# A change to a kernel

A Trainium2 kernel in Tile. Each change is traced through the code before it is run; then its result is given, and at the end why.

## The inputs

From the reference program:

~~~python
D_MODEL = 1024
BATCH = 1
SEQ = 512
DEPTH = 2
GRID_W = 64
CTX_LEN = 256
N_MIXERS = 3
Q_BLOCK = 128
ROPE_THETA = 10000.0
NORM_EPS = 1e-6
N_MOD = 6
MLA_HEADS = 8
MLA_Q_LORA = 512
MLA_KV_LORA = 256
MLA_NOPE = 128
MLA_ROPE = 64
MLA_V = 128
CONV_WIDTH = 3
CONV_DIM = D_MODEL
GQA_HEADS = 16
GQA_KV_HEADS = 8
GQA_HEAD_DIM = 128
MOE_GROUPS = 4
MOE_EXPERTS_PER_GROUP = 8
MOE_EXPERTS = MOE_GROUPS * MOE_EXPERTS_PER_GROUP
MOE_TOP_K = 2
MOE_FF = 512
MOE_BLOCK = 128
kernel_name = "hybrid_mla_conv_gqa_hier_moe_dit"
~~~

The reference program's inputs, by name, type and shape:

~~~text
x: float32 [1, 512, 1024]
c: float32 [1, 1024]
ctx: float32 [1, 256, 1024]
c_ctx: float32 [1024]
w_mod: float32 [2, 1024, 6144]
b_mod: float32 [2, 6144]
norm_mix_g: float32 [2, 1024]
norm_ffn_g: float32 [2, 1024]
mla_w_dq: float32 [1, 1024, 512]
mla_g_q: float32 [1, 512]
mla_w_uq: float32 [1, 512, 1536]
mla_w_dkv: float32 [1, 1024, 320]
mla_g_kv: float32 [1, 256]
mla_w_ukv: float32 [1, 256, 2048]
mla_w_o: float32 [1, 1024, 1024]
conv_w_in: float32 [1, 1024, 3072]
conv_w: float32 [1, 3, 1024]
conv_w_out: float32 [1, 1024, 1024]
gqa_w_qkv: float32 [0, 1024, 4096]
gqa_q_norm_g: float32 [0, 128]
gqa_k_norm_g: float32 [0, 128]
gqa_w_o: float32 [0, 2048, 1024]
moe_w_group: float32 [2, 1024, 4]
moe_b_group: float32 [2, 4]
moe_w_expert: float32 [2, 1024, 32]
moe_b_expert: float32 [2, 32]
moe_w_gate: float32 [2, 32, 1024, 512]
moe_w_up: float32 [2, 32, 1024, 512]
moe_w_down: float32 [2, 32, 512, 1024]
final_norm_g: float32 [1024]
~~~

## The kernel

This version passes the check below. Parts that the changes do not touch are left out, as marked.

~~~python
from contextlib import ExitStack
import numpy as np
import concourse.bass as bass
import concourse.tile as tile
from concourse import mybir
from concourse._compat import with_exitstack
F32 = mybir.dt.float32
F32R = mybir.dt.float32r
BF16 = mybir.dt.bfloat16
I32 = mybir.dt.int32
AF = mybir.ActivationFunctionType
ALU = mybir.AluOpType
AX = mybir.AxisListType.X
PSUM = bass.MemoryType.PSUM
P = 128
D = 1024
SEQ = 512
CTX = 256
NKEY = CTX + SEQ
DEPTH = 2
GRID_W = 64
HEADS = 8
ROPE = 64
NOPE = 128
QL = 512
KVL = 256
EXPERTS = 32
GROUPS = 4
PER = 8
FF = 512
SLOTS = 64
EPS = 1e-6
THETA = 10000.0
TILE = 2048
NTAB = 5
C_ID = 0
C_IOTA = C_ID + P
C_PIDX = C_IOTA + SEQ
C_TIDX = C_PIDX + 1
C_I8 = C_TIDX + 4
C_KEEP = C_I8 + PER
C_TRI = C_KEEP
C_COST = C_TRI + P
C_SINT = C_COST + 128
C_START = C_SINT + 128
C_COSQ = C_START
C_SINQ = C_COSQ + SEQ
C_PERM = C_SINQ + SEQ
C_ALL = C_PERM + P
# ... lines 50 to 74 left out
def backbone(ctx: ExitStack, tc: tile.TileContext, A, out):
    nc = tc.nc
    sync, act, dve, pool, pe = nc.sync, nc.scalar, nc.vector, nc.gpsimd, nc.tensor
    keep = ctx.enter_context(tc.tile_pool(name="keep", bufs=1))
    xq = ctx.enter_context(tc.tile_pool(name="xq", bufs=2))
    oz = ctx.enter_context(tc.tile_pool(name="oz", bufs=4))
    ws = ctx.enter_context(tc.tile_pool(name="ws", bufs=6))
    def wblk(name, dt=F32):
        return ws.tile([P, TILE], dt, tag="w", name=name)
    def ozblk(name, dt=F32R):
        return oz.tile([P, TILE], dt, tag="oz", name=name)
    def xblk(name, dt=F32):
        return xq.tile([P, TILE], dt, tag="x", name=name)
    def split(hi, lo, src, lo_engine=dve):
        act.copy(hi, src)
        lo_engine.tensor_sub(lo, src, hi.bitcast(F32))
    def mm3(o, ah, al, bh, bl, first, last):
        pe.matmul(o, ah, bh, start=first, stop=False)
        pe.matmul(o, ah, bl, start=False, stop=False)
        pe.matmul(o, al, bh, start=False, stop=last)
    st_kv = ExitStack()
    kv = st_kv.enter_context(tc.tile_pool(name="kv", bufs=1))
    st_c = ExitStack()
    cp_ = st_c.enter_context(tc.tile_pool(name="start", bufs=1))
    craw = cp_.tile([P, 2, 8], F32, name="craw")
    act.dma_start(craw[:, 0, :], A["c"][0].rearrange("(p j) -> p j", p=P))
    act.dma_start(craw[:, 1, :], A["c_ctx"].rearrange("(p j) -> p j", p=P))
    cond = cp_.tile([P, 8, 32], F32, name="cond")
# ... lines 103 to 105 left out
    lat = keep.tile([P, 8], F32, name="lat")
    dve.tensor_copy(lat, cond[:, :, 0])
    bcol, gcol = {}, {}
    def load_columns(l, pool_, eng):
        bcol[l] = pool_.tile([P, 6, 8], F32, name=f"bcol{l}{pool_.name}")
        gcol[l] = pool_.tile([P, 2, 8], F32, name=f"gcol{l}{pool_.name}")
        eng.dma_start(bcol[l], A["b_mod"][l].rearrange("(v p j) -> p v j", v=6, p=P))
        eng.dma_start(gcol[l][:, 0], A["norm_mix_g"][l].rearrange("(p j) -> p j", p=P))
        eng.dma_start(gcol[l][:, 1], A["norm_ffn_g"][l].rearrange("(p j) -> p j", p=P))
    def load_x(name, after_first=lambda: None):
        b = [xblk(f"{name}{i}") for i in range(2)]
        xs = [b[t // 2][:, t % 2 * D:(t % 2 + 1) * D] for t in range(4)]
        for t in range(4):
            sync.dma_start(xs[t], A["x"][0, t * P:(t + 1) * P])
            if t == 0:
                after_first()
        return xs
    kc = keep.tile([P, C_KEEP], F32, name="kc")
# ... lines 124 to 127 left out
    ones = keep.tile([P, P], F32, name="ones")
    dve.memset(ones, 1.0)
    nrm = keep.tile([P, 32], F32, name="nrm")
    cw = keep.tile([P, 3, 8], F32, name="cw")
    ones_b = keep.tile([P, P], BF16, name="ones_b")
    dve.memset(ones_b, 1.0)
    tri_b = keep.tile([P, P], BF16, name="tri_b")
    mcol = keep.tile([P, DEPTH, 6, 2, 8], F32, name="mcol")
    R = keep.tile([P, 4, EXPERTS, NTAB], BF16, name="R")
    posm = keep.tile([P, 4, EXPERTS], F32, name="posm")
    novi = keep.tile([1, EXPERTS], I32, name="novi")
    def mod_load(l, g, j, blk):
        wt = blk(f"wm{l}{g}{j}", F32)
        sync.dma_start(wt, A["w_mod"][l].rearrange("(p j) f -> p j f", j=8)[:, j, g * TILE:(g + 1) * TILE])
        return wt.rearrange("k (v p h q) -> k v h p q", v=2, p=P, h=2)
    def mod_product(mps, mv, j, first, last):
        for i in range(4):
            pe.matmul(mps[32 * i:32 * i + 32, :], cond[:, j, :], mv[:, i // 2, i % 2],
                      start=first, stop=last, tile_position=(0, 32 * i))
    def mod_finish(psum, macc, l, g):
        nr = 2 if (l, g) == (0, 0) else 1
        tps = psum.tile([P, 4, P], F32, tag="s1", name=f"mtp{l}{g}")
# ... lines 150 to 159 left out
    def mod_gain(l, v, nr):
        if v in (1, 4):
            for r in range(nr):
                c = mcol[:, l, v, r, :]
                dve.scalar_tensor_tensor(c, c, 1.0, gcol[l][:, 0 if v == 1 else 1, :], op0=ALU.add, op1=ALU.mult)
    def mod_steps(psum, wacc, l, v, h, blk, by_pool):
        mv = {}
        def load(n):
            mv[n] = blk(f"wm{l}{v}{h}{n}").rearrange("p (j f) -> p j f", j=4)
            sync.dma_start(mv[n], A["w_mod"][l].rearrange("(p j) f -> p j f", j=8)[
                :, 4 * n:4 * n + 4, v * D + h * 512:v * D + (h + 1) * 512])
        def step(j):
            w, c = mv[j // 4][:, j % 4], lat[:, j:j + 1]
            if j == 0:
                act.activation(wacc, w, AF.Identity, scale=c)
            elif by_pool:
                if j % 2:
                    dve.tensor_scalar_mul(w, w, c)
                else:
                    act.activation(w, w, AF.Identity, scale=c)
                pool.tensor_add(wacc, wacc, w)
            else:
                dve.scalar_tensor_tensor(wacc, w, c, wacc, op0=ALU.mult, op1=ALU.add)
        def finish():
            ps = psum.tile([P, 8], F32, tag="s1", name=f"mps{l}{v}{h}")
            wv = wacc.rearrange("k (p j) -> k p j", j=8)
            hs = slice(64 * h, 64 * h + 64)
            for j in range(8):
                pe.matmul(ps[hs, j:j + 1], wv[:, :, j], ones[:, :1], start=True, stop=True, tile_position=(0, 64 * h))
            dve.tensor_add(mcol[hs, l, v, 0, :], ps[hs], bcol[l][hs, v, :])
            if h:
                mod_gain(l, v, 1)
        return load, step, finish
    def diag_rows(diag, col):
        dve.tensor_mul(diag.rearrange("k (p j) -> k p j", j=8),
                       ident.unsqueeze(2).to_broadcast([P, P, 8]),
                       col.unsqueeze(1).to_broadcast([P, P, 8]))
    def rstd_of(sp, ss, n, dim, name, within=None):
        if within is None:
            v, s, r, t = (sp.tile([P, n], F32, tag=f"r{k}{n}", bufs=4 if k == "r" else 2, name=name + k) for k in "vsrt")
# ... lines 200 to 207 left out
        dve.tensor_mul(r, r, t)
        return r
    def sq_sum(dst, src, width, junk):
        act.activation(junk[:, :width], src, AF.Square, accum_out=dst)
    def norms(srcs, junk):
        r = []
        def start():
            act.activation(nrm[:, 31:], ones[:, :1], AF.Sqrt)
        def root(i):
            n, at = (3, 1)[i], 15 * i
            v = rstd_of(None, nrm[:, at:at + n], n, D, "", nrm[:, at + n:])
            r.extend(v[:, k:k + 1] for k in range(n))
        def step(i):
            at = 15 * (i // 3) + i % 3
            sq_sum(nrm[:, at:at + 1], srcs[i], D, junk(i))
            if i == 2:
                root(0)
        return r, start, step, lambda: root(1)
    def transposed(tp, src):
        v = src.rearrange("t (p j) -> t j p", j=8)
        for j in range(8):
            pe.transpose(tp[j // 4][:, j % 4, :], v[:, j, :], ident)
    gates = {(l, e, i): None for l in range(DEPTH) for e in range(EXPERTS) for i in range(4)}
    downs = {}
    def load_gates(l, n, blk):
        e, h, w = n // 4, n % 4 // 2, ("moe_w_gate", "moe_w_up")[n % 2]
        if e < EXPERTS:
            b = blk(f"gu{l}_{n}", F32).rearrange("p (j f) -> p j f", j=4)
            sync.dma_start(b, A[w][l, e].rearrange("(p j) f -> p j f", j=8)[:, 4 * h:4 * h + 4, :])
            gates[l, e, n % 4] = b
    def load_down(l, e):
        if e < EXPERTS:
            downs[l, e] = []
            for h in range(2):
                b = wblk(f"d{l}_{e}_{h}").rearrange("p (q f) -> p q f", q=2)
                sync.dma_start(b, A["moe_w_down"][l, e][256 * h:256 * h + 256].rearrange("(q p) f -> p q f", q=2))
                downs[l, e].append(b)
# ... lines 245 to 247 left out
        def load():
            for kh in range(2):
                raw = rawblk(f"wo{nm}{dh}{kh}")
                sync.dma_start(raw.rearrange("p (k f) -> p k f", k=4),
                               wv[:, 4 * kh:4 * kh + 4, dh * 512:(dh + 1) * 512])
                raws.append(raw)
        def make(kh, k):
            if k == 0:
                hi.append(blk(f"woh{nm}{dh}{kh}", F32R))
                lo.append(blk(f"wol{nm}{dh}{kh}", F32R))
            s = slice(k * 512, (k + 1) * 512)
            split(hi[kh][:, s], lo[kh][:, s], raws[kh][:, s], pool if k % 2 else dve)
# ... lines 260 to 263 left out
    def out_projection(psum, sp, l, hi, lo, halves, x, big, within, per_tile):
# ... lines 265 to 269 left out
        for dh in range(2):
            wh, wl = halves[dh]
            for t in range(4):
                ps = psum.tile([P, 512], F32, tag="s1", name=f"op{l}{dh}{t}")
                for k in range(8):
                    s = slice(k % 4 * 512, (k % 4 + 1) * 512)
                    mm3(ps, hi(k)[:, t * P:(t + 1) * P], lo(k)[:, t * P:(t + 1) * P],
                        wh[k // 4][:, s], wl[k // 4][:, s], k == 0, k == 7)
                    if k == 7:
                        within(dh, t)
                if n == 0:
                    for h in range(2):
                        gps = psum.tile([P, 512], F32, tag="s1", name=f"g1ps{l}{h}")
                        pe.matmul(gps, ones, diag[:, h * 512:(h + 1) * 512], start=True, stop=True)
                        act.copy(g1[:, h * 512:(h + 1) * 512], gps)
                tmp = opt[:, n % 4]
                n += 1
                dve.tensor_mul(tmp, ps, g1[:, dh * 512:(dh + 1) * 512])
                xs = x[t][:, dh * 512:(dh + 1) * 512]
                dve.tensor_add(xs, xs, tmp)
                per_tile(dh, t)
    def router_parts(psum, sp, l, x, big):
        NL = GROUPS + EXPERTS
        wr = sp.tile([P, 8, NL], F32, tag="wr", name=f"wr{l}")
        sync.dma_start(wr[:, :, :GROUPS], A["moe_w_group"][l].rearrange("(p j) f -> p j f", j=8))
        sync.dma_start(wr[:, :, GROUPS:], A["moe_w_expert"][l].rearrange("(p j) f -> p j f", j=8))
        bias = sp.tile([P, NL], F32, tag="bge", name=f"bge{l}")
        sync.dma_start(bias[:, :GROUPS], A["moe_b_group"][l].partition_broadcast(P))
        sync.dma_start(bias[:, GROUPS:], A["moe_b_expert"][l].partition_broadcast(P))
        lg = sp.tile([P, 4, NL], F32, tag="lg", name=f"lg{l}")
        shr = sp.tile([P, NL], F32, tag="shr", name=f"shr{l}")
        rs_ = sp.tile([P, 4, 8], F32, tag="rs", name=f"rs{l}")
        hold = {}
        tb = big(f"rtmp{l}")
        dve.memset(tb[:, :1], 0.0)
        fparts = [big(f"fp{l}{i}", BF16).rearrange("p (w f) -> p w f", w=4) for i in range(3)]
        def part(t, w):
            return (fparts[t][:, w] if t < 3 else fparts[w][:, 3]).rearrange("k (j p) -> k j p", j=8)
        def weights():
            ps = psum.tile([P, NL], F32, tag="s1", name=f"shp{l}")
            for j in range(8):
                pe.matmul(ps[:NL, 0:1], wr[:, j, :], mcol[:, l, 3, 0, j:j + 1], start=j == 0, stop=j == 7)
            dg = sp.tile([P, NL], F32, tag="shd", name=f"shd{l}")
            act.copy(dg[:NL, 0:1], ps[:NL, 0:1])
            dve.tensor_scalar_mul(dg[:NL], ident[:NL, :NL], dg[:NL, 0:1])
            for j in range(8):
                dve.tensor_scalar_mul(wr[:, j, :], wr[:, j, :], mcol[:, l, 4, 0, j:j + 1])
            hold["dg"] = dg
        def shifts():
            dg = hold["dg"]
            ps = psum.tile([P, NL], F32, tag="s1", name=f"shb{l}")
            pe.matmul(ps, ones[:NL, :], dg[:NL], start=True, stop=True)
            act.copy(shr, ps)
        def square(t):
            if t == 0:
                hold["xn"] = big(f"xn{l}").rearrange("p (b f) -> p b f", b=2)
                hold["fT"] = big(f"fT{l}").rearrange("p (b j t) -> p b j t", b=2, j=8)
            sq_sum(rs_[:, t, 0:1], x[t], D, tb[:, D:])
        def root(t):
            hold["r", t] = rstd_of(None, rs_[:, t, 0:1], 1, D, "", rs_[:, t, 1:])
        def scaled(t):
            dve.tensor_scalar_mul(hold["xn"][:, t % 2], x[t], hold["r", t])
        def parts_of(t, w):
            v = hold["xn"][:, t % 2].rearrange("k (p j) -> k j p", j=8)
            act.copy(part(t, w), v)
            if w < 2:
                pool.tensor_sub(v, v, part(t, w))
        def turn(t):
            hold[t] = [psum.tile([P, 4, P], F32, tag="s1", name=f"ftp{l}{t}{h}") for h in range(2)]
            transposed(hold[t], x[t])
        def turned(t):
            tp, fT = hold[t], hold["fT"][:, t % 2]
            act.copy(fT[:, :4], tp[0])
            dve.tensor_copy(fT[:, 4:], tp[1])
        def logits(t):
            fT = hold["fT"][:, t % 2]
            ps = psum.tile([P, P], F32, tag="s1", name=f"lgp{l}{t}")
            for j in range(8):
                pe.matmul(ps[:NL], wr[:, j, :], fT[:, j, :], start=j == 0, stop=j == 7)
            lT = sp.tile([P, P], F32, tag="lT", bufs=2, name=f"lT{l}{t}")
            act.copy(lT[:NL], ps[:NL])
            pt = hold["pt", t] = psum.tile([P, NL], F32, tag="s1", name=f"lgt{l}{t}")
            pe.transpose(pt, lT[:NL], ident[:NL, :NL])
        def logits_out(t):
            dve.scalar_tensor_tensor(lg[:, t, :], hold["pt", t], hold["r", t], shr, op0=ALU.mult, op1=ALU.add)
        def keep_clock(n):
            ps = psum.tile([P, 512], F32, tag="s1", name=f"idle{l}{n}")
            for i in range(n):
                pe.matmul(ps, ones_b, fparts[0][:, 0, :512], start=True, stop=True)
        def exp_tables():
            act.activation(nrm[:, 31:], ones[:, :1], AF.Exp)
        def route():
            at = [0]
            def new(*shape):
                n = int(np.prod(shape))
                v = tb[:, at[0]:at[0] + n]
                at[0] += n
                if len(shape) == 2:
                    v = v.rearrange("p (a b) -> p a b", b=shape[1])
                elif len(shape) == 3:
                    v = v.rearrange("p (a b c) -> p a b c", b=shape[1], c=shape[2])
                return v
            def wide(v, w):
                return v.unsqueeze(2).to_broadcast([P, v.shape[1], w])
            def parts2(v):
                return (v[:, :4 * GROUPS].rearrange("p (t g) -> p t g", g=GROUPS),
                        v[:, 4 * GROUPS:].rearrange("p (t e) -> p t e", e=PER))
            def tiled(v):
                return v[:, :, :GROUPS], v[:, :, GROUPS:].rearrange("p t (g e) -> p t g e", g=GROUPS)
            m = [new(4), new(4 * GROUPS)]
            rs = new(4 + 4 * GROUPS)
            rsum = [rs[:, :4], rs[:, 4:]]
            prob, sc = new(4 * NL), new(4 * NL)
            (gp, ep), (gs, es), lgs = parts2(prob), parts2(sc), tiled(lg)
            gq, gh, gk = new(4, GROUPS), new(4, GROUPS), new(4)
            q, o, k = new(4 * GROUPS, PER), [new(4 * GROUPS, PER), new(4 * GROUPS, PER)], m[1]
            ie = i8.unsqueeze(1).to_broadcast([P, 4 * GROUPS, PER])
            ig = i8[:, :GROUPS].unsqueeze(1).to_broadcast([P, 4, GROUPS])
            def deep(v):
                return v.rearrange("p (t g) e -> p t g e", g=GROUPS)
            def each(f, *vs):
                for i in range(2):
                    f(i, (GROUPS, PER)[i], *[v[i] for v in vs])
            keep_clock(34)
            dve.tensor_reduce(m[0], lgs[0], axis=AX, op=ALU.max)
            dve.tensor_reduce(m[1].rearrange("p (t g) -> p t g", g=GROUPS), lgs[1], axis=AX, op=ALU.max)
            dve.tensor_sub(gp, lgs[0], wide(m[0], GROUPS))
            dve.tensor_sub(deep(ep), lgs[1], deep(wide(m[1], PER)))
            act.activation(prob, prob, AF.Exp)
            parts_of(2, 2)
            parts_of(3, 1)
            parts_of(3, 2)
            pr = (gp, ep)
            each(lambda i, w, p: dve.tensor_reduce(rsum[i], p, axis=AX, op=ALU.add), pr)
            dve.reciprocal(rs, rs)
            each(lambda i, w, p: dve.tensor_mul(p, p, wide(rsum[i], w)), pr)
            bt = bias.unsqueeze(1).to_broadcast([P, 4, NL])
            dve.tensor_add(gs, gp, bt[:, :, :GROUPS])
            dve.tensor_add(es.rearrange("p (t g) e -> p t (g e)", g=GROUPS), ep.rearrange("p (t g) e -> p t (g e)", g=GROUPS),
                           bt[:, :, GROUPS:])
            dve.tensor_reduce(m[0], gs, axis=AX, op=ALU.max)
            dve.tensor_reduce(m[1], es, axis=AX, op=ALU.max)
# ... lines 412 to 419 left out
            dve.tensor_mul(gq, gp, gh)
            dve.scalar_tensor_tensor(es, o[0], -1e30, es, op0=ALU.mult, op1=ALU.add)
            dve.tensor_reduce(m[1], es, axis=AX, op=ALU.max)
            dve.tensor_tensor(q, es, wide(m[1], PER), op=ALU.is_lt)
            dve.scalar_tensor_tensor(q, q, 100.0, ie, op0=ALU.mult, op1=ALU.add)
            dve.tensor_reduce(k, q, axis=AX, op=ALU.min)
            dve.tensor_tensor(o[1], ie, wide(k, PER), op=ALU.is_equal)
            dve.tensor_add(q, o[0], o[1])
            asg = sp.tile([P, 4, EXPERTS], BF16, tag="asg", name=f"asg{l}")
            ghe = gh.unsqueeze(3).to_broadcast([P, 4, GROUPS, PER])
            dve.tensor_mul(asg.rearrange("p t (g e) -> p t g e", g=GROUPS), deep(q), ghe)
            pp = psum.tile([P, 4, EXPERTS], F32, tag="s1", name=f"pp{l}")
            for t in range(4):
                for u in range(t + 1):
                    pe.matmul(pp[:, t, :], tri_b if u == t else ones_b, asg[:, u, :], start=u == 0, stop=u == t)
            cp = psum.tile([1, EXPERTS], F32, tag="s1", name=f"cp{l}")
            for u in range(4):
                pe.matmul(cp, ones_b[:, :1], asg[:, u, :], start=u == 0, stop=u == 3)
            keep_clock(10)
            dve.tensor_reduce(gk, gq, axis=AX, op=ALU.add)
            w = [new(4, GROUPS), new(4, GROUPS)]
            for i in range(2):
                dve.tensor_mul(q, ep, o[i])
                dve.tensor_reduce(w[i].rearrange("p t g -> p (t g)"), q, axis=AX, op=ALU.add)
            p1 = new(4, EXPERTS)
            dve.scalar_tensor_tensor(p1, pp, 1.0, asg, op0=ALU.add, op1=ALU.mult)
            dve.tensor_scalar_add(posm, p1, -1.0)
            cs = new(EXPERTS)[:1]
            act.copy(cs, cp)
            def rest():
                ws_ = new(4, GROUPS)
                dve.tensor_add(ws_, w[0], w[1])
                dve.reciprocal(ws_, ws_)
                dve.tensor_mul(ws_, ws_, gh)
                dve.tensor_mul(ws_, ws_, wide(gk, GROUPS))
                for i in range(2):
                    dve.tensor_mul(w[i], w[i], ws_)
# ... lines 457 to 466 left out
                dve.tensor_scalar(th[:, :1], th[:, :1], 0.0, float(SLOTS // 2), op0=ALU.mult, op1=ALU.add)
                dve.tensor_tensor(cmp, cs.unsqueeze(2).to_broadcast([1, EXPERTS, PER]),
                                  th.unsqueeze(1).to_broadcast([1, EXPERTS, PER]), op=ALU.is_gt)
                dve.tensor_reduce(cs, cmp, axis=AX, op=ALU.add)
                dve.tensor_copy(novi, cs)
# ... lines 472 to 474 left out
    def moe(l, x, big, part, weights, start, step, ahead=lambda i: None):
        with ExitStack() as st:
            psum = st.enter_context(tc.tile_pool(name=f"mps{l}", bufs=1, space=PSUM))
            mp = st.enter_context(tc.tile_pool(name=f"mp{l}", bufs=1))
            tA, tB = ozblk(f"mA{l}", F32), ozblk(f"mB{l}", F32)
            xTs = [tA[:, i * 1024:(i + 1) * 1024].rearrange("p (j s) -> p j s", j=8) for i in range(2)]
            yst = mp.tile([P, 2, 512], F32R, name=f"yst{l}")
            ohs = mp.tile([P, 512], F32R, name=f"ohs{l}")
# ... lines 483 to 486 left out
            tab = mp.tile([P, EXPERTS + 1, 2], F32, name=f"tab{l}")
            tabh = mp.tile([P, EXPERTS, 2], F32, name=f"tabh{l}")
            sel = mp.tile([P, 2], F32, name=f"sel{l}")
            NB = 2
            def wgt(name, dt):
                return ozblk(name, dt) if int(name.split("_")[1]) % 11 > 8 else big(name, dt)
            def onehot(pos, first, nb, tag):
                pt = mp.tile([P, 4, nb, SLOTS], BF16, tag=f"pt{nb}", bufs=nb, name=f"pt{l}_{tag}")
                dve.tensor_tensor(pt, pos.unsqueeze(3).to_broadcast([P, 4, nb, SLOTS]),
                                  iota[:, first:first + SLOTS].unsqueeze(1).unsqueeze(1).to_broadcast([P, 4, nb, SLOTS]),
                                  op=ALU.is_equal)
                return pt
            def table(pt, r, nb, c0, tag):
                tb = psum.tile([P, nb, NTAB], F32, tag="xt", name=f"tb{l}_{tag}")
                for i in range(nb):
                    for t in range(4):
                        for h in range(2):
                            pe.matmul(tb[64 * h:64 * h + 64, i, :], pt[:, t, i, :], r[:, t, i, :],
                                      start=t == 0, stop=t == 3, tile_position=(0, 64 * h))
                cc = slice(c0, c0 + nb)
                dve.tensor_reduce(tab[:, cc, 0], tb[:, :, 0:2], axis=AX, op=ALU.add)
                dve.tensor_scalar_add(tab[:, cc, 0], tab[:, cc, 0], 4096.0)
                dve.tensor_reduce(tab[:, cc, 1], tb[:, :, 2:5], axis=AX, op=ALU.add)
            def fetch(pt, dst, js, tag, evac=True, bank="xt"):
                xt = psum.tile([P, len(js), NB * SLOTS], F32, tag=bank, name=f"xt{l}_{tag}_{js[0]}")
# ... lines 512 to 516 left out
                def out_():
                    for j in js:
                        act.activation(dst[:, j, :], xt[:, j - js[0], :], AF.Identity,
                                       bias=mcol[:, l, 3, 0, j:j + 1], scale=mcol[:, l, 4, 0, j:j + 1])
# ... lines 521 to 523 left out
            def gate_up(xT, e, n, gu, between, sl=sl):
                c = FF * n // P
                for j in range(8):
                    for s in range(2):
                        w = gates[l, e, j // 4 * 2 + s]
                        for h in range(P // n):
                            pe.matmul(gu[n * h:n * h + n, s, :], xT[:, j, :n], w[:, j % 4, c * h:c * h + c],
                                      start=j == 0 and s == 0, stop=j == 7 and s == 1, tile_position=(0, n * h))
                    if j in between:
                        between[j]()
                act.activation(sl[:, :c], gu[:, 0, :], AF.Silu)
                dve.tensor_mul(sl[:, :c], sl[:, :c], gu[:, 1, :])
            def h_T(n, tag, sl=sl, hT=hT):
                c = FF * n // P
                tp = psum.tile([P, 256], F32, tag="ht", name=f"htp{l}_{tag}")[:, :c]
                for q in range(c // P):
                    pe.transpose(tp[:, q * P:(q + 1) * P], sl[:, q * P:(q + 1) * P], ident)
                act.copy(hT[:, :c], tp)
            def down(e, n, y, hT=hT):
                d = downs[l, e]
                for i in range(2):
                    for k in ((i, i + 2) if n == SLOTS else (i,)):
                        for h in range(2):
                            for u in (range(1) if n == SLOTS else range(2)):
                                at = 64 * h + n * u
                                s = k % 2 * P + k // 2 * 64 if n == SLOTS else n * (2 * u + k)
                                r = k // 2 if n == SLOTS else u
                                pe.matmul(y[at:at + n, :], hT[:, s:s + n], d[r][:, k % 2, 512 * h:512 * h + 512],
                                          start=k == 0, stop=k == (3 if n == SLOTS else 1), tile_position=(0, at))
            def weighted(y, tw, onehots=True, lo_engine=pool):
                dve.scalar_tensor_tensor(ys, y, tw[:, 1:2], g2, op0=ALU.mult, op1=ALU.mult)
                y0, y1 = yst[:, 0], yst[:, 1]
                act.copy(y0[:64], ys[:64])
                act.copy(y1[64:], ys[64:])
                if onehots:
                    dve.tensor_scalar(ohs, iota, tw[:, 0:1], None, op0=ALU.is_equal)
                lo_engine.tensor_sub(y0[64:], ys[:64], y0[:64].bitcast(F32))
                lo_engine.tensor_sub(y1[:64], ys[64:], y1[64:].bitcast(F32))
            def combine(ns, tag):
                for n in ns:
                    t, h = n // 2, n % 2
                    cps = psum.tile([P, 512], F32, tag="c", bufs=3, name=f"c{l}_{tag}_{n}")
                    pe.matmul(cps, ohs[:, t * P:(t + 1) * P], yst[:, h], start=True, stop=True)
                    xs = x[t][:, 512 * h:512 * h + 512]
                    dve.tensor_add(xs, xs, cps)
            def block(e, pos, first, tag):
                pt = onehot(pos, first, 1, tag)
                xr = psum.tile([P, 512], F32, tag="xt", name=f"xr{l}_{tag}")
# ... lines 572 to 578 left out
                tx = psum.tile([P, 4, 2, SLOTS], F32, tag="ht", name=f"tx{l}_{tag}")
# ... lines 580 to 587 left out
                for q in range(2):
                    c = slice(q * P, (q + 1) * P)
                    gu = psum.tile([P, 2, P], F32, tag="o" if q == 0 else "c", bufs=1 if q == 0 else 3, name=f"gu{l}_{tag}{q}")
# ... lines 591 to 599 left out
                y = psum.tile([P, 512], F32, tag="ht", name=f"y{l}_{tag}")
                dve.tensor_scalar(ohs, iota, tab[:, EXPERTS, 0:1], None, op0=ALU.is_equal)
                for q in range(2):
                    c = slice(q * P, (q + 1) * P)
                    tp = psum.tile([P, P], F32, tag="xt", name=f"htp{l}_{tag}{q}")
# ... lines 605 to 620 left out
                for q, c in enumerate(cs):
                    for t in range(4):
                        cps = psum.tile([P, 2, 256], F32, tag="c", bufs=3, name=f"c{l}_{tag}_{t}{q}")
                        for h in range(2):
                            pe.matmul(cps[:, h], ohs[:, t * P:(t + 1) * P], yst[:, h, c], start=True, stop=True)
                        xs = x[t].rearrange("k (h f) -> k h f", h=2)[:, :, c]
                        dve.tensor_add(xs, xs, cps)
            def further(e, nv):
                with tc.If(nv > 2):
                    block(e, posm[:, :, e:e + 1], 2 * SLOTS, f"p{e}")
                    with tc.If(nv > 3):
                        po = mp.tile([P, 4, 1], F32, tag="po", name=f"po{l}_{e}")
                        dve.tensor_scalar_add(po, posm[:, :, e:e + 1], -float(2 * SLOTS))
                        with tc.For_i(3, nv, 1):
                            dve.tensor_scalar_add(po, po, -float(SLOTS))
                            block(e, po, 0, f"q{e}")
            pts = {}
            def tables(b):
                es = slice(b * NB, (b + 1) * NB)
                pts[b] = onehot(posm[:, :, es], 0, NB, f"b{b}")
                def rest(n=0):
                    table(pts[b], R[:, :, es, :], NB, b * NB, f"b{b}n{n}")
                    for g in range(4):
                        dve.tensor_copy(tabh[32 * g:32 * g + 32, es], tab[64 * (g // 2):64 * (g // 2) + 32, es])
                return rest
# ... lines 646 to 654 left out
            def first(n):
                rest(n)
                rest1(n)
                gps = psum.tile([P, 512], F32, tag="c", bufs=3, name=f"g2ps{l}n{n}")
                for h in range(2):
                    pe.matmul(gps[64 * h:64 * h + 64, :], ones[:, :64], diag[:, h * 512:(h + 1) * 512],
                              start=True, stop=True, tile_position=(0, 64 * h))
                act.copy(g2, gps)
            def expert(e, n, y):
# ... lines 664 to 673 left out
                gu = psum.tile([P, 2, 256], F32, tag="gu", name=f"gu{l}_{e}_{n}")[:, :, :FF * n // P]
# ... lines 675 to 684 left out
            def expert2(e, y):
# ... lines 686 to 690 left out
                def next_(js):
                    if more:
                        fetch(pts[b + 1], xTs[(b + 1) % 2], js, f"b{b + 1}o{e}")
                next_(range(j0, j0 + 2))
                for h, bank in enumerate(("o", "ht")):
                    xt = psum.tile([P, 4, SLOTS], F32, tag=bank, name=f"xo{l}_{e}{h}")
# ... lines 697 to 713 left out
                gate_up(xTo, e, SLOTS, psum.tile([P, 2, 256], F32, tag="gu", name=f"guo{l}_{e}"), between, slo)
                dve.tensor_scalar(ohs, iota, tab[:, EXPERTS, 0:1], None, op0=ALU.is_equal)
                yo = psum.tile([P, 512], F32, tag="xt", name=f"yo{l}_{e}")
                def down_o():
                    down(e, SLOTS, yo, hTo)
                    weighted(yo, tab[:, EXPERTS], False)
                between = {1: lambda: h_T(SLOTS, f"{e}o", slo, hTo), 3: down_o,
                           6: lambda: combine(range(3), f"{e}o"), 7: lambda: combine(range(3, 6), f"{e}o")}
                gate_up(xTs[b % 2][:, :, SLOTS * i:SLOTS * i + SLOTS], e, SLOTS,
                        psum.tile([P, 2, 256], F32, tag="o", name=f"gup{l}_{e}"), between)
# ... lines 724 to 727 left out
            for e in range(EXPERTS):
                b = e // NB
                nv = nc.values_load(novi[0:1, e:e + 1], min_val=0, max_val=SEQ // SLOTS)
                y = psum.tile([P, 512], F32, tag="y", name=f"y{l}_{e}")
                with tc.If(nv > 1) as large:
                    expert2(e, y)
                    further(e, nv)
                with large.Else():
                    with tc.If(nv > 0) as many:
                        expert(e, SLOTS, y)
                    with many.Else():
                        expert(e, SLOTS // 2, y)
                if e % 2 and b + 2 < EXPERTS // NB:
                    tables(b + 2)()
                weighted(y, sel, True, dve if e == EXPERTS - 1 else pool)
                if e == EXPERTS - 1:
                    start()
                    ahead(2)
                    for t in range(4):
                        combine((2 * t, 2 * t + 1), e)
                        if t:
                            step(t - 1)
                    step(3)
                for n in range(4 * e + 11, 4 * e + 15):
                    load_gates(l, n, wgt)
                load_down(l, e + 3)
                if EXPERTS - 3 <= e < EXPERTS - 1:
                    ahead(e - EXPERTS + 3)
    QW = NOPE + ROPE
    KW = KVL + ROPE
    scale = float(QW ** -0.5)
    st_ps = ExitStack()
    psum_ = st_ps.enter_context(tc.tile_pool(name="ps0", bufs=1, space=PSUM))
    class _PS:
        def __init__(self, p, n2, n1):
            self.p, self.n = p, {"s2": n2, "s1": n1}
        def tile(self, shape, dt, tag, name):
            return self.p.tile(shape, dt, tag=tag, name=name, bufs=self.n[tag])
    ps0 = _PS(psum_, 1, 6)
    ckT = [kv.tile([P, 2, NKEY], F32R, name=f"ckT{i}") for i in range(2)]
    kA = kv.tile([P, NKEY], F32R, name="kA")
    kB = kv.tile([P, NKEY], F32R, name="kB")
    kq = kv.tile([P, C_ALL - C_START], F32, name="kq")
    rq = kv.tile([P, 2, 4], F32, name="rq")
    cqT = [xblk(f"cqT{i}", F32R).rearrange("p (j t) -> p j t", j=4) for i in range(2)]
    raws, uq, ukv = {}, {}, {}
    def load_pair(hp):
        a, b = wblk(f"wu{hp}")[:, :8 * QW], wblk(f"wk{hp}")[:, :1024]
        sync.dma_start(a.rearrange("p (j f) -> p j f", j=4),
                       A["mla_w_uq"][0].rearrange("(j p) f -> p j f", p=P)[:, :, hp * 2 * QW:(hp + 1) * 2 * QW])
        sync.dma_start(b.rearrange("p (j f) -> p j f", j=2),
                       A["mla_w_ukv"][0].rearrange("(j p) f -> p j f", p=P)[:, :, hp * 512:(hp + 1) * 512])
        raws[hp] = (a, b)
    def split_q(hp):
        a = raws[hp][0]
        uH, uL = wblk(f"uH{hp}", F32R)[:, :8 * QW], wblk(f"uL{hp}", F32R)[:, :8 * QW]
        av = a.rearrange("p (j h c) -> p j h c", j=4, h=2)
        uH, uL = (x.rearrange("p (j g c) -> p j g c", j=4, g=3) for x in (uH, uL))
        for j in range(4):
            split(uH[:, j, 2, :].rearrange("p (h c) -> p h c", h=2), uL[:, j, 2, :].rearrange("p (h c) -> p h c", h=2),
                  av[:, j, :, NOPE:], dve)
            split(uH[:, j, 0:2, :], uL[:, j, 0:2, :], av[:, j, :, :NOPE], pool)
        uq[hp] = (uH, uL)
    def split_kv(hp):
        b = raws[hp][1]
        kvS = wblk(f"kvS{hp}", F32R)
        for j in range(2):
            s = slice(j * 512, (j + 1) * 512)
            split(kvS[:, s], kvS[:, 1024 + j * 512:1024 + (j + 1) * 512], b[:, s], dve)
        ukv[hp] = kvS.rearrange("p (w j h s c) -> p w j h s c", w=2, j=2, h=2, s=2)
    with st_c:
# ... lines 799 to 803 left out
        gq = sp.tile([P, 4], F32, name="gq")
# ... lines 805 to 819 left out
        ks = sp.tile([P, C_START - C_KEEP], F32, name="ks")
        sync.dma_start(ks, A["consts"][:, C_KEEP:C_START])
        sync.dma_start(kq, A["consts"][:, C_START:])
        gkv = sp.tile([P, KVL], F32, name="gkv")
        sync.dma_start(gkv, A["mla_g_kv"][0].partition_broadcast(P))
        def eblk(name, dt=F32R):
            return sp.tile([P, TILE], dt, tag="e", bufs=4, name=name)
        xTl = sp.tile([P, 8, SEQ], F32, name="xTl")
        xTc = eblk("xTc", F32).rearrange("p (j t) -> p j t", j=8)
        junk = sp.tile([P, D], F32, name="junk")
        dve.tensor_copy(R[:, :, :, 0], kc[:, C_PIDX:C_PIDX + 1].unsqueeze(1).to_broadcast([P, 4, EXPERTS]))
        dve.tensor_copy(R[:, :, :, 1], kc[:, C_TIDX:C_TIDX + 4].unsqueeze(2).to_broadcast([P, 4, EXPERTS]))
        xsrc = x0 + [cx[:, 0], cx[:, 1]]
        xss, xr, xtp = [], [], []
        def x_square(i):
            xss.append(sp.tile([P, 1], F32, tag="xss", bufs=4, name=f"xss{i}"))
            sq_sum(xss[i], xsrc[i], D, junk)
        def x_root(i):
            xr.append(rstd_of(sp, xss[i], 1, D, f"xr{i}"))
        def x_turn(i):
            v = xsrc[i].rearrange("t (p j) -> t j p", j=8)
            xtp.append([ps0.tile([P, 4, P], F32, tag="s1", name=f"xtp{i}{h}") for h in range(2)])
            for j in range(8):
                pe.transpose(xtp[i][j // 4][:, j % 4, :], v[:, j, :], ident)
        def x_turned(i):
            for h, eng in ((0, act.copy), (1, dve.tensor_copy)):
                dst = xTl[:, :, i * P:(i + 1) * P] if i < 4 else xTc[:, :, (i - 4) * P:(i - 3) * P]
                eng(dst[:, 4 * h:4 * h + 4], xtp[i][h])
# ... lines 848 to 860 left out
        mps = ps0.tile([P, 512], F32, tag="s1", name="mps00")
        macc = sp.tile([P, P, 4], F32, name="macc")
# ... lines 863 to 877 left out
        def mod_x(raw, r, j):
            dve.tensor_scalar(raw, raw, mcol[:, 0, 1, r, j:j + 1], mcol[:, 0, 0, r, j:j + 1], op0=ALU.mult, op1=ALU.add)
        def split_wk(j):
            split(wkS[j // 3][:, 0, j % 3], wkS[j // 3][:, 1, j % 3], wdkv[j // 4][:, j % 4], pool)
        def split_wq(j):
            if j % 2 == 0:
                wqS.append(eblk(f"wqS{j // 2}").rearrange("p (w j f) -> p w j f", w=2, j=2))
            split(wqS[j // 2][:, 0, j % 2], wqS[j // 2][:, 1, j % 2], wdq[j // 4][:, j % 4], pool)
        ckv = [ps0.tile([P, 512], F32, tag="s1", name=f"ckv{t}")[:, :KW] for t in range(2)]
        def ckv_mm(t, j):
            if t < 2:
                a, b = aHc[:, j, t * P:(t + 1) * P], aLc[:, j, t * P:(t + 1) * P]
            else:
                u = slice((t - 2) * P, (t - 1) * P)
                a, b = aHl[j // 4][:, j % 4, u], aLl[j // 4][:, j % 4, u]
            mm3(ckv[t], a, b, wkS[j // 3][:, 0, j % 3], wkS[j // 3][:, 1, j % 3], j == 0, j == 7)
        kpe = sp.tile([P, 6, 2, ROPE], F32, name="kpe")
        ckn = {}
        def ckv_norm(ts_):
            ss = sp.tile([P, 2], F32, tag="ss2", bufs=2, name=f"ckss{ts_[0]}")
            for i, t in enumerate(ts_):
                ckn[t] = sp.tile([P, KVL], F32, tag="cn", bufs=4, name=f"ckn{t}")
                sq_sum(ss[:, i:i + 1], ckv[t][:, :KVL], KVL, ckn[t])
            r = rstd_of(sp, ss, 2, KVL, f"ckr{ts_[0]}")
            for i, t in enumerate(ts_):
                dve.scalar_tensor_tensor(ckn[t], ckv[t][:, :KVL], r[:, i:i + 1], gkv, op0=ALU.mult, op1=ALU.mult)
            for t in ts_:
                k_rope(t, ckv[t])
        def k_rope(t, o):
# ... lines 907 to 909 left out
            else:
# ... lines 911 to 914 left out
                tm = sp.tile([P, 4, 2, 16], F32, tag="ktm", bufs=2, name=f"ktm{t}")
# ... lines 916 to 923 left out
        def ckv_T(t):
            tp = ps0.tile([P, 2, 2 * P], F32, tag="s1", name=f"cktp{t}")
            for i in range(2):
                for j in range(2):
                    pe.transpose(tp[:, j, i * P:(i + 1) * P], ckn[t + i][:, j * P:(j + 1) * P], ident)
            ts_ = slice(t * P, (t + 2) * P)
            return ckT[0][:, :, ts_], ckT[1][:, :, ts_], tp
# ... lines 931 to 942 left out
        lat2 = ps0.tile([P, 2, 512], F32, tag="s2", name="ckvl")
        ckv += [lat2[:, i, :KW] for i in range(2)]
        ckv += [ps0.tile([P, 512], F32, tag="s1", name=f"ckv{t}")[:, :KW] for t in (4, 5)]
        cq = [ps0.tile([P, 512], F32, tag="s1", name=f"cq{m}") for m in range(4)]
        def cq_mm(m, j):
            ms = slice(m * P, (m + 1) * P)
            mm3(cq[m], wqS[j // 2][:, 0, j % 2, ms], wqS[j // 2][:, 1, j % 2, ms],
                aHl[j // 4][:, j % 4, :], aLl[j // 4][:, j % 4, :], j == 0, j == 7)
        sqq = [sp.tile([P, SEQ], F32, tag="sqq", bufs=4, name=f"sqq{m}") for m in range(4)]
        def cq_evac(m):
            act.activation(cqT[0][:, m, :], cq[m], AF.Identity, scale=gq[:, m:m + 1])
            act.activation(sqq[m], cq[m], AF.Square)
            dve.scalar_tensor_tensor(cqT[1][:, m, :], cq[m], gq[:, m:m + 1], cqT[0][:, m, :].bitcast(F32),
                                     op0=ALU.mult, op1=ALU.subtract)
            if m:
                dve.tensor_add(sqq[0], sqq[0], sqq[m])
# ... lines 959 to 990 left out
        kps = ps0.tile([P, D], F32, tag="s2", name="kps")
# ... lines 992 to 997 left out
        rps = ps0.tile([P, 4], F32, tag="s1", name="rps")
        for t in range(4):
            pe.matmul(rps[:, t:t + 1], sqq[0][:, t * P:(t + 1) * P], ones[:, :1], start=True, stop=True)
        r = rstd_of(sp, rps, 4, QL, "cqr")
        act.activation(nrm[:, 31:], ones[:, :1], AF.Exp)
        for i in range(2):
            dve.tensor_scalar(rq[:, i], r, scale * (1 - 2 * i), 0.0, op0=ALU.mult, op1=ALU.add)
    with tc.tile_pool(name="att", bufs=1) as sp:
        cosq = kq[:, C_COSQ - C_START:C_COSQ - C_START + SEQ]
        sinq = kq[:, C_SINQ - C_START:C_SINQ - C_START + SEQ]
        permr = sp.tile([P, P], F32R, name="permr")
        wacc = sp.tile([P, 512], F32, name="wacc")
# ... lines 1010 to 1012 left out
        def q_nope(h):
            uH, uL = uq[h // 2]
            ps = ps0.tile([P, SEQ], F32, tag="s1", name=f"q{h}")
            for j in range(4):
                mm3(ps, uH[:, j, h % 2, :], uL[:, j, h % 2, :], cqT[0][:, j, :], cqT[1][:, j, :], j == 0, j == 3)
            qn[h] = sp.tile([P, 2, SEQ], F32R, tag="qn", bufs=2, name=f"qn{h}")
            split(qn[h][:, 0], qn[h][:, 1], ps)
        def q_rope(hp):
            uH, uL = uq[hp]
            ps = ps0.tile([P, SEQ], F32, tag="s1", name=f"qrp{hp}")
            for j in range(4):
                mm3(ps, uH[:, j, 2, :], uL[:, j, 2, :],
                    cqT[0][:, j, :], cqT[1][:, j, :], j == 0, j == 3)
            rr = sp.tile([P, 2, SEQ], F32R, tag="rr", name=f"rr{hp}")
            split(rr[:, 0], rr[:, 1], ps)
            rot = sp.tile([P, 2, SEQ], F32, tag="rot", name=f"rot{hp}")
            dve.tensor_mul(rot[:, 0], ps, cosq)
            return rr, rot
        def q_swap(hp, rr, rot):
            sw = ps0.tile([P, SEQ], F32, tag="s1", name=f"sw{hp}")
            pe.matmul(sw, permr, rr[:, 0], start=True, stop=False)
            pe.matmul(sw, permr, rr[:, 1], start=False, stop=True)
            dve.tensor_mul(rot[:, 1], sw, sinq)
            rt = rot[:, 0]
            dve.tensor_add(rt, rt, rot[:, 1])
            q = sp.tile([P, 3, SEQ], F32R, tag="qr", bufs=2, name=f"qr{hp}")
# ... lines 1039 to 1045 left out
        def values(hp, n):
            kvS = ukv[hp]
            if n == 0:
                for h in range(2):
                    vS[2 * hp + h] = sp.tile([P, 2, 6, P], F32R, tag="v", bufs=3, name=f"v{hp}{h}")
            ps = ps0.tile([P, 2, 2, P], F32, tag="s1", name=f"v{hp}_{n}")
            for i in range(2):
                tt = slice((2 * n + i) * P, (2 * n + i + 1) * P)
                for j in range(2):
                    mm3(ps[:, i], ckT[0][:, j, tt], ckT[1][:, j, tt], kvS[:, 0, j, :, 1, :], kvS[:, 1, j, :, 1, :], j == 0, j == 1)
            for h in range(2):
                v = vS[2 * hp + h]
                split(v[:, 0, 2 * n:2 * n + 2], v[:, 1, 2 * n:2 * n + 2], ps[:, :, h])
        def keys(h):
            kvS = ukv[h // 2]
            kT[h] = sp.tile([P, 2, NKEY], F32R, tag="kT", bufs=2, name=f"kT{h}")
            for lo_, hi_ in ((0, 512), (512, NKEY)):
                kps = ps0.tile([P, 512], F32, tag="s1", name=f"k{h}{lo_}")[:, :hi_ - lo_]
                for j in range(2):
                    mm3(kps, kvS[:, 0, j, h % 2, 0, :], kvS[:, 1, j, h % 2, 0, :],
                        ckT[0][:, j, lo_:hi_], ckT[1][:, j, lo_:hi_], j == 0, j == 1)
                split(kT[h][:, 0, lo_:hi_], kT[h][:, 1, lo_:hi_], kps)
        cols = (slice(0, 512), slice(512, NKEY))
        prob, pT = {}, {}
        def scores(u):
# ... lines 1071 to 1075 left out
            s = ps0.tile([P, D], F32, tag="s2", name=f"s{u}")
# ... lines 1077 to 1083 left out
        def greatest(u, s):
            m = sp.tile([P, 1], F32, tag="m", bufs=2, name=f"m{u}")
            dve.tensor_reduce(m, s[:, :NKEY], axis=AX, op=ALU.max)
            dve.tensor_mul(m, m, rq[:, 1, u % 4:u % 4 + 1])
            return m
        def soft(u, s, m):
            p = sp.tile([P, NKEY], F32, tag="p", bufs=3, name=f"p{u}")
            sm = sp.tile([P, 1], F32, tag="sm", bufs=2, name=f"sm{u}")
            act.activation(p, s[:, :NKEY], AF.Exp, bias=m, scale=rq[:, 0, u % 4:u % 4 + 1], accum_out=sm)
            prob[u] = (p, sm)
        diags = (posm.rearrange("p t e -> p (t e)"), sp.tile([P, P], F32, name="diag"))
        def normalize(u):
            sm = prob[u][1]
            dve.reciprocal(sm, sm)
            d = diags[u % 2]
            dve.tensor_scalar_mul(d, ident, sm)
            prob[u] = (prob[u][0], d)
        def prob_T(u):
            if u % 2 == 0:
                pT[u // 2] = sp.tile([P, 2, 6, 256], F32R, tag="pT", name=f"pT{u // 2}")
# ... lines 1104 to 1107 left out
            for k3 in range(2):
                tp = ps0.tile([P, 3, P], F32, tag="s1", name=f"ptp{u}{k3}")
                for k in range(3):
                    pe.matmul(tp[:, k, :], p[:, (3 * k3 + k) * P:(3 * k3 + k + 1) * P], d, start=True, stop=True)
                out_.append((t[:, 0, 3 * k3:3 * k3 + 3, qq], t[:, 1, 3 * k3:3 * k3 + 3, qq], tp))
            return out_
        def attend(f):
            h = f // 2
            if h % 2 == 0 and f % 2 == 0:
                oT[h // 2] = ozblk(f"oT{h // 2}").rearrange("p (w h t) -> p w h t", w=2, h=2)
            av = ps0.tile([P, 256], F32, tag="s1", name=f"av{f}")
            for k in range(6):
                mm3(av, vS[h][:, 0, k, :], vS[h][:, 1, k, :], pT[f][:, 0, k, :], pT[f][:, 1, k, :], k == 0, k == 5)
            hf = slice(f % 2 * 256, (f % 2 + 1) * 256)
            return oT[h // 2][:, 0, h % 2, hf], oT[h // 2][:, 1, h % 2, hf], av
        side = {u: [] for u in range(34)}
        hold = {}
        def rope_a(hp):
            hold[hp] = q_rope(hp)
        def rope_b(hp):
            q_swap(hp, *hold[hp])
# ... lines 1129 to 1143 left out
        waccs = (wacc, iota)
        halves = [mod_steps(ps0, waccs[i % 2], *lv, i % 2, wblk, True)
                  for i, lv in enumerate((l, v) for l, v in [(0, v) for v in range(2, 6)] + [(1, v) for v in range(2)]
                                         for _ in range(2))]
# ... lines 1148 to 1189 left out
    ps0 = _PS(st_ps.enter_context(tc.tile_pool(name="psb", bufs=1, space=PSUM)), 0, 8)
    sync.dma_start(iota, A["consts"][:, C_IOTA:C_IOTA + SEQ])
    bigp = ctx.enter_context(tc.tile_pool(name="big", bufs=12))
    def big(name, dt=F32):
        return bigp.tile([P, TILE * 4 // mybir.dt.size(dt)], dt, tag="blk", name=name)
# ... lines 1195 to 1200 left out
        def within(dh, t):
            if dh == 1:
                if t:
                    turn(t - 1)
                if t > 1:
                    logits(t - 2)
# ... lines 1207 to 1245 left out
    with tc.tile_pool(name="sm0", bufs=1) as sp:
# ... lines 1247 to 1251 left out
    def load_in(mq, s):
        for h in range(2):
            raw = wblk(f"wi{mq}{s}{h}")
            sync.dma_start(raw.rearrange("p (j f) -> p j f", j=4),
                           win[:, 4 * h:4 * h + 4, s * D + mq * 512:s * D + (mq + 1) * 512])
            raws[mq, s, h] = raw.rearrange("p (j m c) -> p j m c", j=4, m=4)
    def split_in(mm, s, first=dve):
        w = big(f"wis{mm}{s}", F32R).rearrange("p (w j c) -> p w j c", w=2, j=8)
        for h in range(2):
            split(w[:, 0, 4 * h:4 * h + 4], w[:, 1, 4 * h:4 * h + 4], raws[mm // 4, s, h][:, :, mm % 4, :],
                  pool if h else first)
        ws_parts[mm, s] = w
    def ahead(i):
        load_in(0, (1, 2, 0)[i])
        if i == 2:
            split_in(0, 1, pool)
# ... lines 1268 to 1270 left out
    with tc.tile_pool(name="ps1", bufs=1, space=PSUM) as psum_:
        ps1 = _PS(psum_, 0, 8)
        with tc.tile_pool(name="sm1", bufs=1) as sp:
# ... lines 1274 to 1278 left out
            def scaling(i):
                nd[i] = sp.tile([P, P], F32, tag="nd", bufs=4, name=f"nd{i}")
                dve.tensor_scalar_mul(nd[i], ident, ry[i])
            def turn(i):
                v = x1[i].rearrange("t (p j) -> t j p", j=8)
                if i % 2 == 0:
                    tps[i // 2] = [ps1.tile([P, 2, 256], F32, tag="s1", name=f"ytp{i}{k}") for k in range(4)]
                for j in range(8):
                    pe.matmul(tps[i // 2][j // 2][:, j % 2, i % 2 * P:i % 2 * P + P], v[:, j, :], nd[i], start=True, stop=True)
            def turned(q):
                ts = slice(2 * q * P, (2 * q + 2) * P)
# ... lines 1290 to 1313 left out
            wacc = sp.tile([P, 512], F32, name="wacc1")
            def load_half(i):
                halves[i] = mod_steps(ps1, wacc, 1, 2 + i // 2, i % 2, big, False)
                for n in range(2):
                    halves[i][0](n)
            load_half(0)
            for mm in range(8):
# ... lines 1321 to 1327 left out
                for s in (1, 2, 0):
                    cps[s] = ps1.tile([P, SEQ], F32, tag="s1", name=f"bcu{mm}{s}")
                def product(s, j):
                    w = ws_parts[mm, s]
                    mm3(cps[s], w[:, 0, j], w[:, 1, j], aH[j // 4][:, j % 4, :], aL[j // 4][:, j % 4, :], j == 0, j == 7)
# ... lines 1333 to 1354 left out
                z = sp.tile([P, SEQ], F32, tag="z", name=f"z{mm}")
                act.copy(z, cps[1])
                cu = sp.tile([P, SEQ + 2], F32, tag="cu", name=f"cu{mm}")
# ... lines 1358 to 1366 left out
        with tc.tile_pool(name="sm1b", bufs=1) as sp:
# ... lines 1368 to 1372 left out
    def begin():
        sync.dma_start(fgr, A["final_norm_g"].partition_broadcast(P))
        start()
# ... lines 1376 to 1382 left out
_INS = ["x", "c", "ctx", "c_ctx", "w_mod", "b_mod", "norm_mix_g", "norm_ffn_g", "mla_w_dq", "mla_g_q", "mla_w_uq",
        "mla_w_dkv", "mla_g_kv", "mla_w_ukv", "mla_w_o", "conv_w_in", "conv_w", "conv_w_out", "moe_w_group",
        "moe_b_group", "moe_w_expert", "moe_b_expert", "moe_w_gate", "moe_w_up", "moe_w_down", "final_norm_g"]
_OUTS = [((1, SEQ, D), "float32")]
def kernel(**inputs):
# ... lines 1388 to 1391 left out
    for name in _INS:
        a = np.ascontiguousarray(inputs[name])
        arrays[f"in_{name}_dram"] = a
        args[name] = nc.dram_tensor(f"in_{name}_dram", a.shape, mybir.dt.from_np(a.dtype), kind="ExternalInput").ap()
    k = _constants()
    arrays["consts_dram"] = k
    args["consts"] = nc.dram_tensor("consts_dram", k.shape, F32, kind="ExternalInput").ap()
    outs = [nc.dram_tensor(f"out_{i}_dram", s, mybir.dt.from_np(np.dtype(d)), kind="ExternalOutput").ap()
# ... lines 1400 to 1406 left out
~~~

## The check

Each version is built for the chip and then run in the instruction-level simulator with its race detector on. The run must end, and the outputs must be finite and agree with the reference within bounds. A version can fail by a data race, a semaphore race, a deadlock, NaN or inf, wrong values, a read of memory that it has not written, or a refusal by the build. The simulator fills memory that was never written with NaN and refuses most reads of bytes that still belong to an earlier tile. Tile gives a tile its slot at its first write; tiles of one tag take their slots in the order in which the code first writes them, while other ready work may be reordered; a deadlock over slots is found when the kernel is built. The race detector takes semaphore waits and drains, with what follows from them, as order. Queue order serves between TensorE's matmuls and transposes, except in the row-tile case below; on another engine it does not order a compute instruction's write after an earlier compute instruction's read, whatever the distance. It also counts as data races, when nothing orders them, two engines on one PSUM bank and 32-partition quadrant, reads included; two matmuls from different row tiles of one tiling mode into one bank and quadrant; and two Pool instructions in which different Q7 cores both read or both write the same 16 partitions, the cores being counted from each operand's start partition. A wait on an engine's compute instruction covers its earlier compute instructions. Most reads of SBUF or PSUM bytes last written under another tensor's name are refused, padding included.

## Change 1, to the kernel above

~~~diff
--- before.py
+++ after.py
@@ -223,6 +223,10 @@
             if i == 2:
                 root(0)
         return r, start, step, lambda: root(1)
+    def keep_clock(psum, tag, n, name):
+        ps = psum.tile([P, 512], F32, tag=tag, name=f"idle{name}")
+        for i in range(n):
+            pe.matmul(ps, ones_b, ones_b.unsqueeze(1).to_broadcast([P, 4, P]), start=True, stop=True)
     def transposed(tp, src):
         v = src.rearrange("t (p j) -> t j p", j=8)
         for j in range(8):
@@ -352,10 +356,6 @@
             pe.transpose(pt, lT[:NL], ident[:NL, :NL])
         def logits_out(t):
             dve.scalar_tensor_tensor(lg[:, t, :], hold["pt", t], hold["r", t], shr, op0=ALU.mult, op1=ALU.add)
-        def keep_clock(n):
-            ps = psum.tile([P, 512], F32, tag="s1", name=f"idle{l}{n}")
-            for i in range(n):
-                pe.matmul(ps, ones_b, fparts[0][:, 0, :512], start=True, stop=True)
         def exp_tables():
             act.activation(nrm[:, 31:], ones[:, :1], AF.Exp)
         def route():
@@ -390,7 +390,7 @@
             def each(f, *vs):
                 for i in range(2):
                     f(i, (GROUPS, PER)[i], *[v[i] for v in vs])
-            keep_clock(34)
+            keep_clock(psum, "s1", 34, f"a{l}")
             dve.tensor_reduce(m[0], lgs[0], axis=AX, op=ALU.max)
             dve.tensor_reduce(m[1].rearrange("p (t g) -> p t g", g=GROUPS), lgs[1], axis=AX, op=ALU.max)
             dve.tensor_sub(gp, lgs[0], wide(m[0], GROUPS))
@@ -435,7 +435,7 @@
             cp = psum.tile([1, EXPERTS], F32, tag="s1", name=f"cp{l}")
             for u in range(4):
                 pe.matmul(cp, ones_b[:, :1], asg[:, u, :], start=u == 0, stop=u == 3)
-            keep_clock(10)
+            keep_clock(psum, "s1", 10, f"b{l}")
             dve.tensor_reduce(gk, gq, axis=AX, op=ALU.add)
             w = [new(4, GROUPS), new(4, GROUPS)]
             for i in range(2):
@@ -745,9 +745,11 @@
                     ahead(2)
                     for t in range(4):
                         combine((2 * t, 2 * t + 1), e)
+                        keep_clock(psum, "o", 2, f"c{l}{t}")
                         if t:
                             step(t - 1)
                     step(3)
+                    keep_clock(psum, "o", 8, f"d{l}")
                 for n in range(4 * e + 11, 4 * e + 15):
                     load_gates(l, n, wgt)
                 load_down(l, e + 3)
~~~

### Trace

1. The diff in order.
 - Hunk 1 adds a function `keep_clock(psum, tag, n, name)` to `backbone`. It takes one PSUM tile `[P, 512]` F32 on a given tag and issues n matmuls, with `ones_b` stationary and a broadcast of `ones_b` moving.
 - Hunk 2 removes the local `keep_clock(n)` of `router_parts`, whose moving operand was `fparts[0][:, 0, :512]`.
 - Hunks 3 and 4 rewrite the two calls in `route` (34 and 10 matmuls, tag "s1").
 - Hunk 5 adds, for the last expert in `moe`, four calls of 2 matmuls and one call of 8, all on tag "o".

2. Names and scope. `ones_b` is bound in `backbone` by `ones_b = keep.tile([P, P], BF16, name="ones_b")`, above the new function and before any call. In `route`, `psum` is the parameter of `router_parts`. In `moe`, `psum` is the pool opened as `mps{l}`. Two kinds of object therefore reach the function. `_PS.tile(self, shape, dt, tag, name)` accepts `psum.tile([P, 512], F32, tag=tag, name=...)`, and its table has "s1". The plain pool accepts the same call and uses its `bufs=1`. The tile names are idlea0, idleb0, idlec00 to idlec03 and idled0, then the same with 1, so none repeats. Part of `route` is left out; the printed calls all have the new arguments.

3. Is the moving operand legal? `ones_b.unsqueeze(1).to_broadcast([P, 4, P])` has partitions 128 on dim 0, then step 0 count 4, then step 1 count 128. That is 512 columns per matmul, the moving limit. The output is `[P, 512]` F32, 2048 bytes per partition, exactly one PSUM bank. The output is two-dimensional while the moving operand is three-dimensional. `mod_product` already pairs `mps[32 * i:32 * i + 32, :]` with `mv[:, i // 2, i % 2]`, of shape `[128, 128, 4]`, so a 512-column output against a split free dimension builds. Both operands are BF16 and the output is F32, as the PSUM page of the Trainium skill asks of a TensorE write. The SBUF page describes an operand as a start address with step and count pairs, where only dim 0 chooses partitions; a zero step in a later dim re-reads the same row and never leaves it. No printed matmul has a zero step, so this rests on that encoding and leaves a little doubt.

4. Who writes `ones_b`? `dve.memset(ones_b, 1.0)` fills all 128 by 128 elements under that name, in the pool `keep` with bufs=1. No printed line writes it again. Other storage is recycled: `iota` serves as a `wacc` and is reloaded, and `posm` serves as a diagonal. Does `ones_b` share that fate? Its printed uses are `tri_b if u == t else ones_b` and `ones_b[:, :1]`, both reads. The 256-byte row is filled before PE reads it, with Tile's wait on the memset. That rules out an unwritten read.

5. The removed read of `fparts[0]`. The old idle matmuls tied PE to the first part written by `act.copy(part(t, w), v)`. Without them the 34 matmuls can become ready earlier. Could they overtake and take an "s1" slot that an earlier tile needs? Tiles of one tag are first written in code order, so idlea follows the last `logits` tile and precedes `pp` and `cp`. The tile has no reader, so its release depends only on its own matmuls. It holds no slot while waiting for another engine. For idleb the predecessor is `cp`, whose reader `act.copy(cs, cp)` comes later in code; with 8 "s1" buffers on the printed pools, `cp` and `pp` may still be live while idleb has another slot. If a slot must be freed first, it belongs to tiles older than `pp`, whose readers do not depend on idleb. The `fparts` tiles remain alive through `part`, so an earlier release of one read changes nothing in the data.

6. PSUM space in `moe`. Tags printed are "xt", "ht", "gu", "o" and "y" with one buffer each, and "c" with 3. The total is 8 banks, the whole of PSUM. Tag "o" exists already: `tag="o" if q == 0 else "c", bufs=1 if q == 0 else 3`, and `gup` in `expert2`. The new tile is no larger than a bank, and its buffer count is the default 1, which agrees. No bank is added.

7. Slot order on "o" with one buffer. At e = 31 the earlier "o" tiles are those inside `tc.If(nv > 1)`: `xo310` in `expert2`, then `gup`, and in `block` the `gu` of q = 0. All their uses are by code inside the conditional, which Tile schedules as a discrete unit. `gup` is read by `gate_up`'s `act.activation(sl[:, :c], gu[:, 0, :], AF.Silu)` and the following `dve.tensor_mul`. Could idlec write that bank while ACT or DVE still reads? The new tile's first matmul waits on the release of the old one, which depends on all accessors. The bodies of `expert` and parts of `expert2` are left out and are not guessed at; what follows the conditional uses `y`, `sel`, `ohs` and `yst`, and no "o" tile.

8. The loop by hand at e = 31. t = 0: `combine((0, 1), 31)` uses two "c" banks, then idlec{l}0 writes "o" twice. t = 1: `combine((2, 3))`, idlec{l}1 twice, `step(0)`. t = 3: `combine((6, 7))`, idlec{l}3 twice, `step(2)`. Then come `step(3)` and idled eight times. Each of the five tiles replaces one that only PE wrote, so release waits on PE's own earlier matmuls, which complete in program order. No cycle can close. DVE reads "c" banks in `dve.tensor_add(xs, xs, cps)` while PE writes "o": different banks, so no collision.

9. Row tiles and accumulation. The idle matmuls use all 128 rows. `gate_up` writes "o" with `tile_position=(0, n * h)`, row tile 0 over K = 128. No pair of distinct row tiles meets in the bank. Every idle matmul has `start=True, stop=True`, so `first_mm` clears the bits of that one bank only; the groups of "c" and "y" lie in other banks. Values are 128.0, finite, and never read. Tags in pools opened afterwards begin with their own writes.

10. Weighing. The riskiest new access is PE's write into the single "o" buffer after the conditional, since ACT and DVE last read that bank; the release of `gup`, which depends on every accessor, closes it, and the later idle tiles have PE as their only user. The remaining doubt is the zero-step moving operand at the build and the hidden bodies of `expert` and `expert2`. No printed line leads to a fault, and no output value depends on the new tiles. The forecast is that the version passes.

Verdict before the run: it passes the check (chance of passing: 90 in 100).

### Result

The version passed the check.

## Why change 1 passed

A near version read memory that it had not written, or went out of bounds:

~~~text
RuntimeError: Attempt to read data for sbuf tensor R_100 (id: 18) accessed memory that's partially uninitialized
~~~

From that version to this one:

~~~diff
--- before.py
+++ after.py
@@ -227,5 +227,5 @@
         ps = psum.tile([P, 512], F32, tag=tag, name=f"idle{name}")
         for i in range(n):
-            pe.matmul(ps, ones_b, R.rearrange("p t e n -> p (t e n)")[:, :512], start=True, stop=True)
+            pe.matmul(ps, ones_b, ones_b.unsqueeze(1).to_broadcast([P, 4, P]), start=True, stop=True)
     def transposed(tp, src):
         v = src.rearrange("t (p j) -> t j p", j=8)
~~~

The weakest place is the moving operand of the idle matmuls, because the code chooses freely which bytes PE reads although nothing uses the product. The rule comes from the checker and the message: every byte that such a matmul reads must have been written, even if its result is discarded.

Here both operands are `ones_b`, filled whole by `dve.memset(ones_b, 1.0)`. The broadcast `[P, 4, P]` only repeats those 128 columns, and the run shows that the zero-step operand is accepted.

The near version read `R.rearrange("p t e n -> p (t e n)")[:, :512]`. `R` holds 4 x 32 x 5 = 640 elements per partition. The printed start-up writes fill only `R[:, :, :, 0]` and `R[:, :, :, 1]`, two of five entries in each group; the first 512 elements also cover entries 2 to 4. The message says `R_100` was "partially uninitialized". The reading call is likely `keep_clock(psum, "s1", 34, f"a{l}")` in layer 0, which precedes the gate weights in `route`; the lines that write entries 2 to 4 are left out.

The kernel before the change read `fparts[0][:, 0, :512]`, which `act.copy(part(t, w), v)` writes.

On a chip. No chip run of this version is shown, and a pass in the simulator leaves that open.

The trace in hindsight. The forecast was right. Step 4 decided it: it names the memset that fills `ones_b` before any read. One statement there is incomplete and so false: "Its printed uses are `tri_b if u == t else ones_b` and `ones_b[:, :1]`". The idle matmul is a third printed use, `pe.matmul(ps, ones_b, ...)`, also only a read. Step 8's "Each of the five tiles replaces one that only PE wrote, so release waits on PE's own earlier matmuls" is false of the first tile: `idlec{l}0` follows the "o" tiles of the conditional, and of these `gup` is read by ACT and DVE in `gate_up`, so the release waits on such readers too, as steps 7 and 10 say. Recounted, step 3's 4 x 128 = 512 columns and 2048 bytes, and step 6's five single banks plus three, are right. The result settles step 3's doubt about the zero-step operand in the build and simulator. Steps 7 and 10 rested partly on the left-out bodies of `expert` and `expert2`.

To carry over. When a filler matmul whose product is unread gets a new moving operand, check that every element of the slice is written before the first call, counting the interleaved entries of a tile that is filled in stages.
